# A change to a kernel

A Trainium2 kernel in Tile. Each change is traced through the code before it is run; then its result is given, and at the end why.

## The inputs

From the reference program:

~~~python
D_MODEL = 1024
BATCH = 1
SEQ = 256
DEPTH = 1
GRID_W = 64
CTX_LEN = 256
EPS = 1e-6
S5_WIDTH = D_MODEL
S5_GROUP = 16
S5_GROUPS = S5_WIDTH // S5_GROUP
S5_STATE = 64
S5_DT_MIN = 1e-3
S5_DT_MAX = 1e-1
SSD_WIDTH = 2 * D_MODEL
SSD_HEADDIM = 64
SSD_HEADS = SSD_WIDTH // SSD_HEADDIM
SSD_GROUPS = 8
SSD_HPG = SSD_HEADS // SSD_GROUPS
SSD_STATE = 128
SSD_CONV = 5
SSD_CHUNK = 128
SSD_CONV_DIM = SSD_WIDTH + 2 * SSD_GROUPS * SSD_STATE
SSD_DT_MIN = 1e-3
SSD_DT_MAX = 1e-1
IN_STATE_COLS = S5_WIDTH + SSD_CONV_DIM + 2 * SSD_HEADS
IN_COLS = IN_STATE_COLS + SSD_WIDTH + 2 * D_MODEL
IN_SPLITS = (S5_WIDTH, S5_WIDTH + SSD_CONV_DIM, IN_STATE_COLS, IN_STATE_COLS + SSD_WIDTH, IN_STATE_COLS + SSD_WIDTH + D_MODEL)
N_EXPERTS = 32
TOP_K = 4
D_EXPERT = D_MODEL
SWIGLU_ALPHA = 1.702
SWIGLU_LIMIT = 7.0
MOE_BLOCK = 128
kernel_name = 'hybrid_s5_ssd_moe_dit_block'
~~~

The reference program's inputs, by name, type and shape:

~~~text
x: float32 [1, 256, 1024]
c: float32 [1, 1024]
ctx: float32 [1, 256, 1024]
c_ctx: float32 [1024]
ada_w: float32 [1, 1024, 6144]
ada_b: float32 [1, 6144]
norm_mix_w: float32 [1, 1024]
w_in: float32 [1, 1024, 9280]
s5_lam_re: float32 [1, 2, 64, 64]
s5_lam_im: float32 [1, 2, 64, 64]
s5_log_dt: float32 [1, 2, 64]
s5_b_re: float32 [1, 2, 64, 64, 16]
s5_b_im: float32 [1, 2, 64, 64, 16]
s5_c_re: float32 [1, 2, 64, 16, 64]
s5_c_im: float32 [1, 2, 64, 16, 64]
s5_d: float32 [1, 1024]
s5_glu_w: float32 [1, 1024, 1024]
s5_glu_b: float32 [1, 1024]
ssd_conv_w: float32 [1, 5, 4096]
ssd_conv_b: float32 [1, 4096]
ssd_dt_bias: float32 [1, 2, 32]
ssd_a_log: float32 [1, 2, 32]
ssd_d: float32 [1, 32]
ssd_norm_w: float32 [1, 2048]
w_branch_a: float32 [1, 1024, 1024]
w_branch_b: float32 [1, 2048, 1024]
w_out: float32 [1, 1024, 1024]
norm_ffn_w: float32 [1, 1024]
router_w: float32 [1, 1024, 32]
router_b: float32 [1, 32]
moe_w_gate: float32 [1, 32, 1024, 1024]
moe_b_gate: float32 [1, 32, 1024]
moe_w_up: float32 [1, 32, 1024, 1024]
moe_b_up: float32 [1, 32, 1024]
moe_w_down: float32 [1, 32, 1024, 1024]
moe_b_down: float32 [1, 32, 1024]
final_norm_w: float32 [1024]
~~~

## The kernel

This version passes the check below. Parts that the changes do not touch are left out, as marked.

~~~python
import math
from contextlib import ExitStack
import concourse.bass as bass
import concourse.tile as tile
from concourse import mybir
from concourse.masks import make_identity
F32 = mybir.dt.float32
F32R = mybir.dt.float32r
BF16 = mybir.dt.bfloat16
I32 = mybir.dt.int32
U32 = mybir.dt.uint32
AF = mybir.ActivationFunctionType
ALU = mybir.AluOpType
ET = mybir.EngineType
PSUM = bass.MemoryType.PSUM
DRAM = bass.MemoryType.DRAM
P = 128
D = 1024
KD = D // P
NTOK = 256
EPS = 1e-6
NE = 32
NG = 8
CAP = 64
NBW = 11, 6
NW, NH, NL = 4, 3, 3
LOOK = 2
S5POS = 0, 1, 3, 5
PRIO = dict(gemm=-1, conv=-1, out=0, decay=0, vgen=0, states=0, wgen=0, tables=0, other=-1)
PACE = dict(out=1, decay=1, vgen=1, states=1, wgen=1, tables=1)
NEAR = 100
def bcast(ap, axis, n):
    a = ap.unsqueeze(axis)
    shape = list(a.shape)
    shape[axis] = n
    return a.to_broadcast(shape)
def build(tc, I, out, dbg=None, upto=99):
# ... lines 38 to 42 left out
    const = es.enter_context(tc.tile_pool(name="const", bufs=1))
    dram = es.enter_context(tc.tile_pool(name="dram", bufs=1, space=DRAM))
    ident = const.tile([P, P], F32, name="ident")
    make_identity(nc, ident)
    ones = const.tile([P, P], F32, name="ones")
    pool.memset(ones, 1.0)
    def tri(name, base, cm, step, t=None):
        t = const.tile([P, P], F32, name=name) if t is None else t
        pool.affine_select(out=t, in_=ones, compare_op=ALU.is_ge, fill=0.0, base=base,
                           pattern=[[step, P]], channel_multiplier=cm)
        return t
    triUL = const.tile([P, 2, P], F32, name="triUL")
# ... lines 55 to 58 left out
    epsc = const.tile([P, 1], F32, name="epsc")
    dve.memset(epsc, EPS)
    halfpi = const.tile([P, 1], F32, name="halfpi")
    dve.memset(halfpi, math.pi / 2)
    md = dram.tile([2, 4, 512], F32, name="md")
    def modrow(dst, v):
        act.dma_start(dst, md.rearrange("h j n -> (h j) n")[2 * v:2 * v + 2].rearrange("a n -> (a n)").partition_broadcast(P))
    late = ExitStack()
    L = late.enter_context(tc.tile_pool(name="late", bufs=1))
    W = late.enter_context(tc.tile_pool(name="wstream", bufs=NW))
    H = late.enter_context(tc.tile_pool(name="whi", bufs=NH))
    ps = late.enter_context(tc.tile_pool(name="ps", bufs=1, space=PSUM))
    front = ExitStack()
    F = front.enter_context(tc.tile_pool(name="front", bufs=1, side="right"))
    def mm_ps(name="mm"):
        return ps.tile([P, 512], F32, tag="mm", name=name, bufs=2)
    def aux_ps(name="aux"):
        return ps.tile([P, 512], F32, tag="aux", name=name, bufs=2)
    def s5_ps(name="s5"):
        return ps.tile([P, 512], F32, tag="s5", name=name, bufs=2)
    def y_ps(name="yps"):
        return ps.tile([P, 512], F32, tag=name, name=name, bufs=1)
    cc = F.tile([P, 2, KD], F32, name="cc")
    sp.dma_start(cc, I["ccol"])
    xall = [F.tile([P, D], F32, tag=("R", "et", "rt", "et")[t], name="xall", bufs=1 + t % 2) for t in range(4)]
    for t in range(4):
        act.dma_start(xall[t], (I["xp"], I["ctx"])[t // 2][t % 2 * P:t % 2 * P + P, :])
    s5p = F.tile([P, 3, 64], F32, tag="cv3", name="s5p", bufs=2)
    sp.dma_start(s5p, I["s5p"])
    def param(shape, src, name):
        t = F.tile(shape, F32, name=name)
        pool.dma_start(t, src)
        return t
    adab1 = param([P, 16], I["adab1"], "adab1")
    nmw = param([P, KD], I["nmw"], "nmw")
    wdt = F.tile([P, KD, 64], F32, tag="cv0", name="wdt", bufs=2)
    pool.dma_start(wdt, I["wdt"])
    arow = F.tile([P, 64], F32, tag="cv1", name="arow", bufs=2)
    pool.dma_start(arow, I["alog"].partition_broadcast(P))
    dtb = F.tile([P, 64], F32, tag="cv2", name="dtb", bufs=2)
# ... lines 99 to 105 left out
    s5b = L.tile([P, 2, 64, 16], F32, tag="l8a", name="s5b")
    pool.dma_start(s5b, I["s5b"])
    sil = F.tile([P, 2, KD], F32, name="sil")
    act.activation(sil, cc, AF.Silu)
    scl = F.tile([P, KD, 32], F32, name="scl")
    dve.tensor_copy(scl[:, :, 0:16], bcast(sil[:, 0, :], 2, 16))
    dve.tensor_copy(scl[:, :, 16:32], bcast(sil[:, 1, :], 2, 16))
    ss = F.tile([P, 4], F32, name="ss")
    for t in range(4):
        junk = F.tile([P, D], F32, tag="xw1", name="junk")
        act.activation(junk, xall[t], AF.Square, accum_out=ss[:, t:t + 1])
    rstd = F.tile([P, 4], F32, name="rstd")
    act.activation(rstd, ss, AF.Sqrt, scale=1.0 / D, bias=epsc)
# ... lines 119 to 121 left out
    xT = L.tile([P, KD, 512], F32, tag="ybT", name="xT")
# ... lines 123 to 128 left out
    def s5_discretise():
        lr, li, ld = s5p[:, 0, :], s5p[:, 1, :], s5p[:, 2, :]
        n = [0]
        both = F.tile([P, 32, 64], F32, tag="Y", name="s5small")
        E, small = both[:, 0:18].rearrange("p (a k) g -> p a k g", a=2), both[:, 18:32]
        def t():
            n[0] += 1
            return small[:, n[0] - 1, :]
# ... lines 137 to 145 left out
        act.activation(th, x, AF.Tanh, scale=0.5)
        r8 = F.tile([P, 64], F32, name="r8")
        act.activation(r8, x, AF.Exp, scale=8.0)
        MAGIC = 12582912.0
# ... lines 150 to 160 left out
        act.activation(sn, y, AF.Sin, scale=0.5)
        act.activation(ab, y, AF.Abs, scale=0.5)
        act.activation(cs, ab, AF.Sin, scale=-1.0, bias=halfpi)
        em = ex
        mask = F.tile([P, 64], I32, tag="rot", name="s5mask", bufs=2)
# ... lines 166 to 192 left out
        fri = F.tile([P, 2, 64], F32, tag="adab", name="s5f")
# ... lines 194 to 204 left out
        tw = F.tile([P, 4, 64], F32, tag="dg", name="s5tw")
        def cmul(o0, o1, a0, a1, b, nb):
            w = tw[:, :nb, :]
            ar, ai = E[:, 0, a0:a1, :], E[:, 1, a0:a1, :]
            br, bi = bcast(E[:, 0, b, :], 1, nb), bcast(E[:, 1, b, :], 1, nb)
            dve.tensor_mul(w, ai, bi)
            dve.tensor_mul(E[:, 0, o0:o1, :], ar, br)
            dve.tensor_sub(E[:, 0, o0:o1, :], E[:, 0, o0:o1, :], w)
            dve.tensor_mul(w, ai, br)
            dve.tensor_mul(E[:, 1, o0:o1, :], ar, bi)
            dve.tensor_add(E[:, 1, o0:o1, :], E[:, 1, o0:o1, :], w)
# ... lines 216 to 218 left out
        EP = L.tile([P, 2, 9, 64], F32, name="EP")
        pool.tensor_copy(EP[0:64], E[0:64])
        pool.tensor_copy(EP[64:128], E[64:128, :, ::-1, :])
        root = F.tile([P, 2, 64], F32, name="root")
# ... lines 223 to 244 left out
    s5["Bb"] = F.tile([P, 2, 66, 16], F32, name="Bb")
    pool.memset(s5["Bb"][:, :, 64:66, :], 0.0)
    def matvec(pe, dst, wt, c, k):
        for j in range(4):
            pe.matmul(dst[32 * j:32 * j + 32, c * P:(c + 1) * P], scl[:, k], wt[:, j * P:(j + 1) * P], start=(k == 0), stop=(k == KD - 1))
    def ada_tile(n):
        n %= NW + NH + NL
        if n < NW:
            return W.tile([P, 512], F32, tag="w", name="ada")
        return H.tile([P, 512], F32, tag="hl"[n >= NW + NH], name="ada", bufs=NH if n < NW + NH else NL)
    uh = [L.tile([P, 4, 512], F32R, tag=f"uh{i}", name=f"uh{i}") for i in range(2)]
    ul = [L.tile([P, 4, 512], F32R, tag=f"ul{i}", name=f"ul{i}") for i in range(2)]
    modc = F.tile([P, 2, 2, KD], F32, name="modc")
    sc1 = F.tile([P, 2, KD], F32, name="sc1")
    m1, m1t = aux_ps(), aux_ps()
    for c in range(4):
# ... lines 261 to 264 left out
        r1 = F.tile([P, P], F32, tag="us", name="r1")
# ... lines 266 to 271 left out
        for k in (2 * c, 2 * c + 1):
# ... lines 273 to 278 left out
            dve.tensor_tensor(l_, xT[:, k], h_.bitcast(F32), op=ALU.subtract)
    def mm3(out, a, b, first, last):
        pe.matmul(out, a[0], b[0], start=first, stop=False)
        pe.matmul(out, a[0], b[1], start=False, stop=False)
        pe.matmul(out, a[1], b[0], start=False, stop=last)
    def split(src, lo):
        w = W.tile([P, 512], F32, tag="w", name="w")
        sp.dma_start(w, src)
        hi = H.tile([P, 512], F32R, tag="h", name="hi")
        act.copy(hi, w)
        low = H.tile([P, 512], F32R, tag="l", name="low", bufs=NL)
        lo.tensor_tensor(low, w, hi.bitcast(F32), op=ALU.subtract)
        return hi, low
    U_dram = [dram.tile([P, 8, 64], F32, name=f"U{ct}") for ct in range(8)]
    def column(src, x, n, lo):
        pt = mm_ps()
        nk = src.shape[1]
        for k in range(nk):
            kk = k % 4
            if kk == 0:
                w = split(src[:, k:k + 4].rearrange("p k c -> p (k c)"), lo)
            mm3(pt[:, 0:n], [a[:, kk * P:(kk + 1) * P] for a in w], x(k), k == 0, k == nk - 1)
        return pt
    def ux(n):
        return lambda k: (uh[k // 4][:, k % 4, 0:n], ul[k // 4][:, k % 4, 0:n])
    id16 = F.tile([P, 16], F32, name="id16")
# ... lines 305 to 307 left out
    def ssd_dt():
        act.activation(arow, arow, AF.Exp)
        wdh = H.tile([P, KD, 64], F32R, tag="h", name="wdh")
        act.copy(wdh, wdt)
        wdl = H.tile([P, KD, 64], F32R, tag="l", name="wdl", bufs=NL)
# ... lines 313 to 316 left out
        dtr = F.tile([64, 512], F32, tag="Ut", name="dtr")
# ... lines 318 to 322 left out
        dtt = F.tile([P, 4, 4, 64], F32, tag="et", name="dtt", bufs=2)
        dtt = [dtt[:, i] for i in range(4)] + [F.tile([P, 4, 64], F32, tag="xtok", name="dtq")]
        def tt():
            n[0] += 1
            return dtt[n[0]]
# ... lines 328 to 330 left out
        act.activation(e, e, AF.Exp, scale=-1.0)
# ... lines 332 to 340 left out
        dt = F.tile([P, 4, 64], F32, tag="dg", name="dt")
        dve.scalar_tensor_tensor(dt, q, 2.0, x, op0=ALU.mult, op1=ALU.add)
        dtA = F.tile([P, 4, 64], F32, tag="Cn", name="dtA")
# ... lines 344 to 351 left out
        arows = F.tile([64, 256], F32, tag="us", name="arows")
        act.copy(arows, pr[0:64, 0:256])
        acd = dram.tile([64, 256], F32, name="acd")
        act.dma_start(acd, arows)
        lnd = F.tile([P, 2, 64], F32, name="lnd")
        act.activation(lnd, dt[:, 0:2], AF.Ln)
        acs = F.tile([P, 2, 64], F32, name="acs")
# ... lines 359 to 370 left out
        wend = F.tile([P, 8, 32], F32, name="wend")
# ... lines 372 to 375 left out
    ybT = L.tile([P, 16, 256], F32, tag="ybT", name="ybT")
    gate = {}
    def mixers():
        plan = Plan(nc)
        pe, dve, act, pool, sp = plan.pe, plan.dve, plan.act, plan.pool, plan.sp
        tile_, mark, slot = plan.tile, plan.mark, plan.slot
# ... lines 382 to 384 left out
        def add(kind, src, n, *who):
            cols.append((kind, src, n, who))
# ... lines 387 to 398 left out
        def gemm():
            blocks = [(i, k) for i, c in enumerate(cols) for k in range(0, KD, 4)]
            seq, raw, cut = blocks, {}, {}
            def load(b):
                raw[b] = tile_(W, [P, 512], F32, "w", NW)
                i, k = b
                sp.dma_start(raw[b], cols[i][1][:, k:k + 4].rearrange("p k c -> p (k c)"))
            def parts_of(b):
                w = raw.pop(b)
                yield "act", w, slot("h", NH)
                hi = tile_(H, [P, 512], F32R, "h", NH)
                act.copy(hi, w)
                lo = dve if plan.clock["dve"] + 600 < plan.clock["pool"] + 1200 else pool
                yield lo.name, hi, slot("l", NL)
                low = tile_(H, [P, 512], F32R, "l", NL)
                lo.tensor_tensor(low, w, hi.bitcast(F32), op=ALU.subtract)
                cut[b] = hi, low
            for b in seq[:NW]:
                yield "sp",
                load(b)
            for b in seq[:LOOK]:
                yield from parts_of(b)
            for n, b in enumerate(seq):
                if n + LOOK < len(seq):
                    yield from parts_of(seq[n + LOOK])
                i, k = b
                kind, src, w_, who = cols[i]
                if k == 0:
                    if i >= 2:
                        yield "pe", ("free", i - 2)
                    acc[i] = tile_(ps, [P, 512], F32, "mm", 2, True)
                pt = acc[i][:, 0:w_]
                yield "pe", cut[b][0], cut[b][1]
                w = cut.pop(b)
                for kk in range(4):
                    a = [x[:, kk * P:(kk + 1) * P] for x in w]
                    x = ux(w_)(k + kk)
                    pe.matmul(pt, a[0], x[0], start=(k + kk == 0), stop=False)
                    pe.matmul(pt, a[0], x[1], start=False, stop=False)
                    pe.matmul(pt, a[1], x[0], start=False, stop=(k + kk == KD - 1))
                if k:
                    mark(("col", i))
                plan.at("gemm", n / len(seq))
                if n + NW < len(seq):
                    yield "sp", slot("w", NW)
                    load(seq[n + NW])
        def take(*who):
            i = where[who]
            return i, acc[i], ("col", i)
# ... lines 448 to 477 left out
        def sigmoids():
            for v in range(2):
                n = 4 - 2 * v
                tags = [(F, "et")] * 2 if v == 0 else [(L, "xl")] * 2 + [(L, "mb")] * 2
                for m in range(8):
                    yield "act", ("col", where["gate", v, m]), ("out", NG - 1), AF.Sigmoid
                    if m % n == 0:
                        t_ = tile_(tags[m // n][0], [P, n, 256], F32, tags[m // n][1], 2)
                    i, pt, _ = take("gate", v, m)
                    gate[v, m] = t_[:, m % n]
                    act.activation(gate[v, m], pt[:, 0:256], AF.Sigmoid)
                    mark(("free", i))
# ... lines 490 to 502 left out
        def outer(dst, a, b, negate, name):
            shape = list(dst.shape[2:])
            t1 = tile_(F, [P] + shape, F32, name, 1)
            ee, cc_ = [bcast(x, 3, shape[2]) for x in a], [bcast(x, 2, shape[1]) for x in b]
            dve.tensor_mul(t1, ee[1], cc_[1])
            yield "dve",
            dve.tensor_mul(dst[:, 0], ee[0], cc_[0])
            yield "dve",
            dve.tensor_sub(dst[:, 0], dst[:, 0], t1)
            yield "dve",
            t2 = tile_(F, [P] + shape, F32, name, 1)
            dve.tensor_mul(t2, ee[1], cc_[0])
            yield "dve",
            dve.tensor_mul(dst[:, 1], ee[0], cc_[1])
            yield "dve",
            if negate:
                dve.scalar_tensor_tensor(dst[:, 1], dst[:, 1], -1.0, t2, op0=ALU.mult, op1=ALU.subtract)
            else:
                dve.tensor_add(dst[:, 1], dst[:, 1], t2)
        Vs, Ss = {}, {}
        ys = []
        def vgen():
            for n in range(16):
                g0 = 4 * n
                plan.at("vgen", n / 16)
                if n:
                    yield "dve", ("turned", n - 1)
                V = tile_(F, [P, 2, 4, 16, 8], F32, "V", 1)
                yield "dve",
                yield from outer(V, [Bb[:, ri, g0:g0 + 4, :] for ri in range(2)],
                                 [EP[:, ri, 7::-1, g0:g0 + 4].rearrange("p t g -> p g t") for ri in range(2)], False, "vtv")
                Vs[n] = V
                mark(("V", n))
        tabs = {}
        def tables():
            for qt in range(4):
# ... lines 539 to 541 left out
                T = tile_(F, [P, 2, 16, 34], F32, "T")
                R = tile_(F, [P, 16, 64], F32, "R")
# ... lines 544 to 566 left out
        def states():
            for qt in range(4):
                yield "dve", ("T", qt)
                T, R = tabs.pop(qt)
                Y = tile_(F, [P, 2, 16, 64], F32, "Y")
# ... lines 572 to 619 left out
                S = tile_(L, [P, 2, 16, 32], F32, "l4a")
# ... lines 621 to 633 left out
        def outputs():
            for qt in range(4):
# ... lines 636 to 645 left out
                sd = dram.tile([16, 4, 4, 240], F32, name=f"strip{qt}")
# ... lines 647 to 681 left out
                def apply(b):
                    yield "pe", ("S", qt)
                    for ri in range(2):
                        for j in range(4):
                            pe.matmul(yb[32 * j:32 * j + 32, b * P:(b + 1) * P], Ss[qt][:, ri, 4 * j + b],
                                      Wts[b][:, ri, j].rearrange("p t h -> p (t h)"),
                                      start=(b == 0 and ri == 0), stop=False, skip_group_check=True)
# ... lines 689 to 729 left out
        cv = {}
        def conv(first):
            for n in range(first, 4 * NG, 2):
                g, i = n // 4, n % 4
# ... lines 734 to 751 left out
        def gates_z():
            for g in range(NG):
                for i in range(2):
                    yield ("act", ("col", where["ssd", g, 4 + i]), AF.Silu) + ((("out", g - 2),) if g > 1 else ())
                    if i == 0:
                        zt = cv[g, 4] = tile_(F, [P, 2, 256], F32, "zt", 2)
                    c, pt, _ = take("ssd", g, 4 + i)
                    act.activation(zt[:, i, :], pt[:, 0:256], AF.Silu)
                    mark(("free", c))
                mark(("z", g))
# ... lines 762 to 783 left out
        def aux():
            return tile_(ps, [P, 512], F32, "aux", 2, True)
        def ssd():
            for g in range(NG):
                plan.at("out", g / NG)
                h4 = slice(4 * g, 4 * g + 4)
                def scale(dst, src, i):
                    dve.tensor_tensor(dst.rearrange("p a (h c) -> p a h c", h=4), src.rearrange("p a (h c) -> p a h c", h=4),
                                      bcast(wend[:, i:i + 2, h4], 3, 64), op=ALU.mult)
                def tokens(s_):
                    px = aux()
                    for c_ in range(2):
                        for i in range(2):
                            pe.transpose(px[:, c_ * 256 + i * P:c_ * 256 + (i + 1) * P], cv[g, i][:, s_, c_ * P:(c_ + 1) * P], ident)
                    return px.rearrange("p (c x) -> p c x", c=2)
# ... lines 799 to 806 left out
                BT = cv[g, 2]
# ... lines 808 to 814 left out
                CT = cv[g, 3]
# ... lines 816 to 846 left out
                for d_ in range(2):
# ... lines 848 to 853 left out
                    for m_ in range(2):
                        yield "pe", et, rt, pv
                        for i in range(2):
                            for c_ in range(2):
                                cl = slice(c_ * P, (c_ + 1) * P)
                                for hh in range(2):
# ... lines 860 to 862 left out
                                    else:
                                        lhs, rhs = pv[:, d_, (c_ if d_ == 0 else 1 - c_), 64 * h:64 * h + 64], rt[:, h, cl]
                                    pe.matmul(py[64 * hh:64 * hh + 64, i * 256 + c_ * P:i * 256 + (c_ + 1) * P], lhs, rhs,
                                              start=(d_ == 0 and m_ == 0 and i == 0 and c_ == 0), stop=(d_ == 1 and m_ == 1),
                                              skip_group_check=True)
                    mark(("used", 2 * g + d_))
                yield "dve", py
                yv = tile_(L, [P, 2, 256], F32, "mb", 2)
                for i in range(2):
                    dve.scalar_tensor_tensor(yv[:, i], cv[g, i][:, 0], ssdd[:, 2 * g + i:2 * g + i + 1], py[:, i * 256:(i + 1) * 256],
                                             op0=ALU.mult, op1=ALU.add)
                yield "dve", ("z", g)
# ... lines 875 to 884 left out
                rs = tile_(F, [P, 2], F32, "rs", 2)
                act.activation(rs, pn[:, 0:2], AF.Sqrt, scale=1.0 / 256, bias=epsc)
                yield "dve", rs
                dve.reciprocal(rs, rs)
# ... lines 889 to 898 left out
        plan.add(gemm(), "gemm")
        for first in range(2):
            plan.add(conv(first), "conv")
        plan.add(inputs(), "other")
        plan.add(modulations(), "other")
# ... lines 904 to 911 left out
        plan.run()
        return plan, ys[0]
    ssd_dt()
    for q4 in range(4):
# ... lines 916 to 921 left out
    def parts(name, tags, src):
        if len(tags) > 1:
            h_, l_ = (L.tile([P, 8, 256], F32R, tag=tags[i], name=name + "hl"[i]) for i in range(2))
        else:
            both = L.tile([P, 2, 8, 256], F32R, tag=tags[0], name=name)
            h_, l_ = both[:, 0], both[:, 1]
        for i in range(4):
            o = slice(2 * i, 2 * i + 2)
            act.copy(h_[:, o], src[:, o])
            dve.tensor_tensor(l_[:, o], src[:, o], h_[:, o].bitcast(F32), op=ALU.subtract)
        return lambda k: (h_[:, k], l_[:, k])
    yx = parts("y", ("uh0", "uh1"), yT)
    yah = L.tile([P, 8, 256], F32R, tag="ul0", name="yah")
    yal = L.tile([P, 8, 256], F32R, tag="ul1", name="yal")
    for m in range(8):
        pt = column(I["glu"][m], yx, 256, lo_late)
        sg = F.tile([P, 256], F32, tag=("us", "Ut")[m % 2], name="sg")
        act.activation(sg, pt[:, 0:256], AF.Sigmoid, bias=glub[:, m:m + 1])
        dve.tensor_mul(sg, yT[:, m], sg)
        act.copy(yah[:, m], sg)
        dve.tensor_tensor(yal[:, m], sg, yah[:, m].bitcast(F32), op=ALU.subtract)
    mT = L.tile([P, 8, 256], F32, tag="l8a", name="mT")
# ... lines 944 to 949 left out
    keep = es.enter_context(tc.tile_pool(name="keep", bufs=1, side="right", reuse_waits="tile"))
    h2 = keep.tile([P, 2, D], F32, name="h2")
    bst = [keep.tile([96, D], BF16, name=f"bst{i}") for i in range(3)]
    oneh = keep.tile([96, NE], BF16, name="oneh")
    for s_ in range(3):
        dve.tensor_copy(oneh[32 * s_:32 * s_ + 32, :], ident[32 * s_:32 * s_ + 32, 32 * s_:32 * s_ + 32])
    for i in range(3):
        bt = L.tile([96, D], F32, tag="bt", name="mbias")
# ... lines 958 to 966 left out
    BW = es.enter_context(tc.tile_pool(name="moew", bufs=NBW[0], side="right", reuse_waits="tile"))
# ... lines 968 to 975 left out
    gm = L.tile([P, D], F32, tag="l4a", name="gm")
    modrow(gm, 0)
    for h in range(4):
        wt = [split(I["wo"][h][:, 2 * i:2 * i + 2].rearrange("p k c -> p (k c)"), lo_late) for i in range(4)]
        hs = slice(256 * h, 256 * h + 256)
        xlat = L.tile([P, 2, 256], F32, tag="xl", name="xlat", bufs=2)
# ... lines 982 to 992 left out
    M = es.enter_context(tc.tile_pool(name="moe", bufs=1, reuse_waits="tile"))
    experts.more = es.enter_context(tc.tile_pool(name="moew2", bufs=NBW[1], reuse_waits="tile"))
    moe(tc, I, out, dbg, M, BW, ident, ones, triUs, epsc, modrow, h2, oneh, bst, experts)
    es.close()
LOG = None
class Plan:
    SETS = {AF.Silu: 1, AF.Exp: 2, AF.Sqrt: 3, AF.Sigmoid: 4, AF.Gelu_apprx_tanh: 5}
    def __init__(self, nc):
        self.clock = dict.fromkeys(("pe", "dve", "act", "pool", "sp", "dma"), 0.0)
        self.ready, self.used, self.slots, self.psum = {}, {}, {}, set()
        self.last, self.table, self.streams, self.writer, self.pos = 0.0, 0, [], {}, {}
        self.pe, self.dve, self.act, self.pool, self.sp = (
            Planned(self, name, eng) for name, eng in
            (("pe", nc.tensor), ("dve", nc.vector), ("act", nc.scalar), ("pool", nc.gpsimd), ("sp", nc.sync)))
    def tile(self, pool, shape, dt, tag, bufs=1, psum=False):
        t = pool.tile(shape, dt, tag=tag, name=tag, bufs=bufs)
        self.ready[t.name] = self.slot(tag, bufs)
        self.slots.setdefault(tag, []).append(t.name)
        if psum:
            self.psum.add(t.name)
        return t
    def slot(self, tag, bufs):
        of = self.slots.get(tag, [])
        return self.used.get(of[-bufs], 0.0) if len(of) >= bufs else 0.0
    def mark(self, name):
        self.ready[name] = self.last
    def add(self, stream, prio):
        self.streams.append((prio, stream))
    def when(self, step):
        eng, *needs = step
        t = self.clock[eng]
        for n in needs:
            if isinstance(n, (int, float)):
                t = max(t, n)
            elif isinstance(n, tuple):
                if n not in self.ready:
                    return None
                t = max(t, self.ready[n])
            elif isinstance(n, AF):
                t += 1300 * (self.SETS.get(n, self.table) != self.table)
            else:
                t = max(t, self.ready.get(key(n), 0.0))
        return t
    def run(self):
        live = []
        for name, gen in self.streams:
            step = next(gen, None)
            if step is not None:
                live.append([name, gen, step])
        while live:
            times = [self.when(e[2]) for e in live]
            first = min(t for t in times if t is not None)
            eng = live[times.index(first)][2][0]
            among = [e for e, t in zip(live, times) if t is not None and t <= first + NEAR and e[2][0] == eng]
            e = min(among, key=self.rank)
            e[2] = next(e[1], None)
            if e[2] is None:
                live.remove(e)
    def at(self, name, fraction):
        self.pos[name] = fraction
    def rank(self, e):
        name = e[0]
        return PRIO[name] + PACE.get(name, 0) * (self.pos.get(name, 0) - self.pos.get("gemm", 0))
def key(x):
    return getattr(x, "tensor", x).name
class Planned:
    def __init__(self, plan, name, eng):
        self.plan, self.name, self.eng = plan, name, eng
    def __getattr__(self, op):
        fn, plan, name = getattr(self.eng, op), self.plan, self.name
        def call(*args, **kw):
            aps = [a for a in (*args, *kw.values()) if hasattr(a, "shape")]
            out, ins = aps[0], aps[1:]
            n = math.prod(out.shape[1:])
            start = max([plan.clock[name]] + [plan.ready.get(key(a), 0.0) - 60 * (plan.writer.get(key(a)) == name) for a in aps])
            if op == "dma_start":
                plan.clock[name] = start + 60
                plan.clock["dma"] = max(plan.clock["dma"], start + 500) + max(math.prod(out.shape) * 4 / 360, 450)
                end = plan.clock["dma"] + 1600
            else:
                cost = self.cost(op, args, kw, out, ins, n)
                end = plan.clock[name] = start + cost
                end += 60
            for a in aps:
                plan.used[key(a)] = max(plan.used.get(key(a), 0.0), end)
            plan.ready[key(out)] = end
            plan.writer[key(out)] = name if op != "dma_start" else None
            plan.last = end
            r = fn(*args, **kw)
            if LOG is not None: LOG.append((name, start, end, op, key(out), r))
            return r
        return call
    def cost(self, op, args, kw, out, ins, n):
        plan, name = self.plan, self.name
        if name == "pe":
            wide = ins[0]
            m = math.prod(wide.shape[1:])
            part = 0.25 if m <= 32 else 0.5 if m <= 64 else 1
            if op == "transpose":
                return 109 * wide.shape[0] / P
            return max(n, 16) * (4 if ins[1].dtype == F32 else 1) * 0.42 * part
        if name == "act":
            f = next((a for a in args if isinstance(a, AF)), None)
# ... lines 1096 to 1102 left out
        if op == "reciprocal":
            return 63 + 6.3 * n
        fast = op in ("tensor_copy", "tensor_scalar") and not any(key(a) in plan.psum for a in (out, *ins))
        return 63 + (0.52 if fast else 1.05) * n
def rms_rows(nc, pl, src, epsc, name):
    T = src.shape[1]
    ss = pl.tile([P, T], F32, name=name + "ss")
    for t in range(T):
        junk = pl.tile([P, D], F32, tag="xe", name=name + "junk", bufs=2)
        nc.scalar.activation(junk, src[:, t], AF.Square, accum_out=ss[:, t:t + 1])
    nc.scalar.activation(ss, ss, AF.Sqrt, scale=1.0 / D, bias=epsc)
    nc.vector.reciprocal(ss, ss)
    return ss
class Shared:
    def __init__(self, M, pst):
        self.M, self.pst, self.got = M, pst, {}
    def sb(self, tag, cols, bufs=1, dt=F32):
        if tag not in self.got:
            self.got[tag] = self.M.tile([P, cols], dt, tag=tag, name=tag, bufs=bufs)
        return self.got[tag]
    def ps(self, key, tag, bufs):
        if key not in self.got:
            self.got[key] = self.pst(tag, bufs)
        return self.got[key]
def moe(tc, I, out, dbg, M, BW, ident, ones, triUs, epsc, modrow, h2, oneh, bst, load):
    nc = tc.nc
    dve, act, pe, pool, sp = nc.vector, nc.scalar, nc.tensor, nc.gpsimd, nc.sync
    es = ExitStack()
    ps = es.enter_context(tc.tile_pool(name="moeps", bufs=1, space=PSUM, reuse_waits="tile"))
    def pst(tag, bufs):
        return ps.tile([P, 512], F32, tag=tag, name="p_" + tag, bufs=bufs)
    nfw = M.tile([P, D], F32, tag="ye", name="nfw", bufs=1)
    act.dma_start(nfw, I["nfw"].partition_broadcast(P))
    wsc = M.tile([P, D], F32, tag="gf", name="wsc", bufs=1)
    modrow(wsc, 2)
    dve.scalar_tensor_tensor(wsc, wsc, 1.0, nfw, op0=ALU.add, op1=ALU.mult)
    shf = M.tile([P, D], F32, tag="ye", name="shf", bufs=1)
    modrow(shf, 1)
    r = rms_rows(nc, M, h2, epsc, "f")
    xf = load.more.tile([P, 2, D], F32, tag="w", name="xf")
    xh = M.tile([P, 2, D], F32R, tag="xh", name="xh")
    xl = M.tile([P, 2, D], F32R, name="xl")
# ... lines 1145 to 1148 left out
    rw = M.tile([P, KD, NE], F32, tag="oST", name="rw")
    act.dma_start(rw, I["rw"])
    rb = M.tile([P, NE], F32, name="rb")
    act.dma_start(rb, I["rb"].partition_broadcast(P))
    xfT = []
    for k in range(0, KD, 2):
        pt = pst("gu", 2)
        for kk in range(2):
            for t in range(2):
                pe.transpose(pt[:, kk * 256 + t * P:kk * 256 + (t + 1) * P], xf[:, t, (k + kk) * P:(k + kk + 1) * P], ident)
        if k % 4 == 0:
            xfT.append(M.tile([P, 4, 256], F32, tag="xe", name="xfT", bufs=2))
        act.copy(xfT[k // 4][:, k % 4:k % 4 + 2].rearrange("p k t -> p (k t)"), pt)
    plT = pst("t", 2)
    for k in range(KD):
        pe.matmul(plT[0:NE, 0:256], rw[:, k], xfT[k // 4][:, k % 4], start=(k == 0), stop=(k == KD - 1))
    lgT = M.tile([NE, 256], F32, tag="oSg", name="lgT")
    act.copy(lgT, plT[0:NE, 0:256])
    pl = pst("t", 2)
    for t in range(2):
        pe.transpose(pl[:, t * NE:(t + 1) * NE], lgT[:, t * P:(t + 1) * P], ident[0:NE, 0:NE])
    lg = M.tile([P, 2, NE], F32, name="lg")
    dve.tensor_tensor(lg, pl[:, 0:2 * NE].rearrange("p (t e) -> p t e", t=2), bcast(rb, 1, 2), op=ALU.add)
    dbg("lg", lg)
    for t in range(2):
        act.copy(xh[:, t], xf[:, t])
        pool.tensor_tensor(xl[:, t], xf[:, t], xh[:, t].bitcast(F32), op=ALU.subtract)
    iot = M.tile([P, NTOK], F32, name="iot")
    pool.iota(iot, pattern=[[1, NTOK]], base=0, channel_multiplier=0, allow_small_or_imprecise_dtypes=True)
    v8 = M.tile([P, 2, 8], F32, name="v8")
    i8 = M.tile([P, 2, 8], U32, name="i8")
    i8f = M.tile([P, 2, 8], F32, name="i8f")
    ge = M.tile([P, 2, 4], F32, name="ge")
    nm = M.tile([P, 2], F32, name="nm")
    sm = M.tile([P, 2], F32, name="sm")
    gate = M.tile([P, 2, NE], F32, name="gate")
    sel = M.tile([P, 2, NE], F32, name="sel")
# ... lines 1186 to 1190 left out
    oh = M.tile([P, 2, 4, NE], F32, tag="oxu", name="oh")
# ... lines 1192 to 1197 left out
    dve.reciprocal(sm, sm)
    pr = pst("t", 2)
    pe.matmul(pr[:, 0:NE], triUs, sel[:, 0], start=True, stop=True)
    pe.matmul(pr[:, NE:2 * NE], triUs, sel[:, 1], start=True, stop=False)
# ... lines 1202 to 1204 left out
    posm = M.tile([P, 2, NE], F32, name="posm")
# ... lines 1206 to 1208 left out
    pos3 = M.tile([P, 2, NE // 2, 3], F32, name="pos3")
# ... lines 1210 to 1218 left out
    cnt = M.tile([1, NE], I32, name="cnt")
# ... lines 1220 to 1222 left out
    gf = M.tile([P, D], F32, tag="gf", name="gf")
    modrow(gf, 3)
    wts = load.wts
    def gemm(dst, e, i, lhs, c):
        nq = P // c
        n = D // nq
        for q in range(nq):
            pe.matmul(dst[c * q:c * q + c, 0:n], oneh[:, e:e + 1].to_broadcast([96, c]), bst[i][:, n * q:n * q + n],
                      start=True, stop=False)
        for k in range(KD):
            for q in range(nq):
                w, o = wts[e, i, (k * D + n * q) // load.unit], (k * D + n * q) % load.unit
                pe.matmul(dst[c * q:c * q + c, 0:n], lhs(k), w[:, o:o + n], start=False, stop=(k == KD - 1))
    def swiglu(pg, pu, g_, s_, u_):
        dve.tensor_scalar(g_, pg, 7.0, None, op0=ALU.min)
        sg = act.activation(s_, g_, AF.Sigmoid, scale=1.702)
        dve.tensor_scalar(u_, pu, -7.0, 7.0, op0=ALU.max, op1=ALU.min)
        dve.scalar_tensor_tensor(u_, u_, 1.0, g_, op0=ALU.add, op1=ALU.mult)
        return sg, dve.tensor_mul(u_, u_, s_)
    class Pair:
        def __init__(self, e0):
            self.e0 = e0
            S = self.S = M.tile([P, 2, 3, CAP], F32R, tag="S", name="S", bufs=2)
            dve.tensor_tensor(S, bcast(bcast(iot[:, 0:CAP], 1, 3), 1, 2), bcast(pos3[:, :, e0 // 2], 3, CAP), op=ALU.is_equal)
            self.Xe = M.tile([P, KD, P], F32, tag="xe", name="xe", bufs=2)
            for k0 in range(0, KD, 4):
                pt = pst("t", 2)
                for k in range(4):
                    n = 0
                    for t in range(2):
                        for x in (xh, xl):
                            pe.matmul(pt[:, k * P:(k + 1) * P], x[:, t, (k0 + k) * P:(k0 + k + 1) * P],
                                      S[:, t, 0:2].rearrange("p j s -> p (j s)"), start=(n == 0), stop=(n == 3))
                            n += 1
                act.copy(self.Xe[:, k0:k0 + 4].rearrange("p k s -> p (k s)"), pt)
        def slots(self):
            S, e0 = self.S.bitcast(F32), self.e0
            pt = pst("t", 2)
            for o in range(2):
                for t in range(2):
                    pe.transpose(pt[:, (2 * o + t) * P:(2 * o + t + 1) * P], S[:, t, o:o + 2].rearrange("p j s -> p (j s)"), ident)
            self.ST = M.tile([P, 2, 2, P], F32, tag="ST", name="ST", bufs=1)
            act.copy(self.ST.rearrange("p o t c -> p (o t c)"), pt)
            pg = pst("t", 2)
            for o in range(2):
                for t in range(2):
                    pe.matmul(pg[:, 2 * o:2 * o + 2], S[:, t, o:o + 2].rearrange("p j s -> p (j s)"), gate[:, t, e0:e0 + 2],
                              start=(t == 0), stop=(t == 1))
            self.gs = M.tile([P, 2, 2], F32, tag="gs", name="gs", bufs=2)
            dve.tensor_copy(self.gs.rearrange("p o j -> p (o j)"), pg[:, 0:4])
            self.y = M.tile([P, 2, 512], F32, tag="ye", name="ye")
        def inner(self, j):
            e = self.e0 + j
            pg, pu = pst("gu", 2), pst("gu", 2)
            def xe(k):
                return self.Xe[:, k, j * CAP:(j + 1) * CAP]
            gemm(pg, e, 0, xe, CAP)
            gemm(pu, e, 1, xe, CAP)
            g_, s_, u_ = (M.tile([P, 512], F32, tag=n, name=n) for n in ("ag", "as", "au"))
            self.u = u_
            return swiglu(pg, pu, g_, s_, u_)
        def outer(self, j):
            e = self.e0 + j
            u_ = self.u
            pa = pst("t", 2)
            for q in range(4):
                pe.transpose(pa[:, q * P:(q + 1) * P], u_[:, q * P:(q + 1) * P], ident)
            aT = M.tile([P, 4, 2, CAP], F32, tag="aT", name="aT")
            act.copy(aT.rearrange("p a b s -> p (a b s)"), pa)
            if j == 0:
                self.slots()
            py = pst("y", 2)
            for q in range(2):
                pe.matmul(py[64 * q:64 * q + 64], oneh[:, e:e + 1].to_broadcast([96, CAP]), bst[2][:, 512 * (q ^ j):512 * (q ^ j) + 512],
                          start=True, stop=False)
            for k in range(KD):
                for q in range(2):
                    c = k * D + 512 * (q ^ j)
                    pe.matmul(py[64 * q:64 * q + 64], aT[:, k % 4, k // 4], wts[e, 2, c // load.unit][:, c % load.unit:c % load.unit + 512],
                              start=False, stop=(k == KD - 1))
            for nh in range(2):
                rows = slice(64 * (nh ^ j), 64 * (nh ^ j) + 64)
                dve.scalar_tensor_tensor(self.y[rows, nh], py[rows], self.gs[rows, nh, j:j + 1], gf[rows, 512 * nh:512 * nh + 512],
                                         op0=ALU.mult, op1=ALU.mult)
        def scatter(self, t):
            for nh in range(2):
                pc = pst("sc", 2)
                pe.matmul(pc, self.ST[:, nh, t], self.y[:, nh], start=True, stop=True)
                ya = h2[:, t, 512 * nh:512 * nh + 512]
                dve.tensor_add(ya, ya, pc)
    def extra_in(e, base, c, T):
        nq = P // c
        n = D // nq
        nb = n // P
        S = T.sb("oS", 128).rearrange("p (t s) -> p t s", t=2)[:, :, 0:c]
        Sg = T.sb("oSg", 256).rearrange("p (t q s) -> p t q s", t=2, q=nq)
        i_ = iot[:, base:base + c]
        for t in range(2):
            dve.tensor_scalar(S[:, t], i_, posm[:, t, e:e + 1], None, op0=ALU.is_equal)
        for t in range(2):
            dve.tensor_scalar(Sg[:, t], bcast(i_, 1, nq), posm[:, t, e:e + 1], gate[:, t, e:e + 1], op0=ALU.is_equal, op1=ALU.mult)
        pt = T.ps("t0", "t", 2)
        m = 0
        for t in range(2):
            for x in (xh, xl):
                for q in range(nq):
                    pe.matmul(pt[c * q:c * q + c, 0:n], S[:, t], x.bitcast(F32)[:, t, n * q:n * q + n], start=(m == 0), stop=(m == 3))
                m += 1
        xt = T.sb("oaT", 512)[:, 0:n]
        act.copy(xt, pt[:, 0:n])
        pt = T.ps("t1", "t", 2)
        for b in range(nb):
            pe.transpose(pt[:, b * P:(b + 1) * P], xt[:, b * P:(b + 1) * P], ident)
        xu = T.sb("oxu", 512)[:, 0:n]
        act.copy(xu, pt[:, 0:n])
        Xe = xu.rearrange("p (b q s) -> p b q s", b=nb, q=nq)
        pg, pu = T.ps("g", "gu", 2), T.ps("u", "gu", 2)
        gemm(pg, e, 0, lambda k: Xe[:, k % nb, k // nb], c)
        gemm(pu, e, 1, lambda k: Xe[:, k % nb, k // nb], c)
        pt = T.ps("t0", "t", 2)
        for t in range(2):
            pe.transpose(pt[:, t * P:(t + 1) * P], Sg[:, t].rearrange("p q s -> p (q s)"), ident)
        ST = T.sb("oST", 256)
        act.copy(ST, pt[:, 0:256])
        g_, s_ = (T.sb(nm_, 512)[:, 0:n] for nm_ in ("ag", "as"))
        swiglu(pg[:, 0:n], pu[:, 0:n], g_, s_, xu)
    def extra_out(e, c, T, Tp, after=()):
        nq = P // c
        n = D // nq
        nb = n // P
        ST, u_ = T.sb("oST", 256), T.sb("oxu", 512)
        pa = Tp.ps("t1", "t", 2)
        for b in range(nb):
            pe.transpose(pa[:, b * P:(b + 1) * P], u_[:, b * P:(b + 1) * P], ident)
        aT = T.sb("oaT", 512)[:, 0:n]
        first = [act.copy(aT, pa[:, 0:n])]
        aT = aT.rearrange("p (b q s) -> p b q s", b=nb, q=nq)
        py = Tp.ps("t0", "t", 2)
        gemm(py, e, 2, lambda k: aT[:, k % nb, k // nb], c)
        ys = u_[:, 0:n]
        for q in range(nq):
            o = slice(c * q, c * q + c)
            first.append(dve.tensor_mul(ys[o], py[o, 0:n], gf[o, n * q:n * q + n]))
        for a, b in zip(first, after):
            tc.add_manual_dep(a.ins, b.ins.name, mybir.DependencyInfo(mybir.DependencyClass.NoSync, mybir.DependencyReason.DATA), reason="order")
        per = 512 // n
        banks = [Tp.ps(*b, 2) for b in (("sc0", "sc"), ("sc1", "sc"), ("t1", "t"), ("t0", "t"))]
        for t0 in range(0, 2, per):
            for t in range(t0, t0 + per):
                for q in range(nq):
                    o = slice(c * q, c * q + c)
                    pe.matmul(banks[t0 * nq + q][:, (t - t0) * n:(t - t0 + 1) * n], ST[o, t * P:(t + 1) * P], ys[o], start=True, stop=True)
            for q in range(nq):
                ya = h2[:, t0:t0 + per, n * q:n * q + n]
                dve.tensor_add(ya, ya, banks[t0 * nq + q].rearrange("p (t n) -> p t n", t=per))
    engs = [ET.PE, ET.Activation, ET.DVE]
    def overflow(e, n, rest, T):
        if not rest:
            return
        base, c = rest[0]
        with tc.If(n > base):
            overflow(e, n, rest[1:], T)
            extra_in(e, base, c, T)
            if base > CAP:
                extra_out(e, c, T, T)
    pair = Pair(0)
    last = None
    for e in range(NE):
        load.until(e + 1, sum(NBW))
        n = nc.values_load(cnt[0:1, e:e + 1], engines=engs, min_val=0, max_val=NTOK)
        T = Shared(M, pst)
        overflow(e, n, [(CAP, 32), (96, 32), (128, 64), (192, 64)], T)
        after = pair.inner(e % 2)
        this = pair
        if e % 2 == 0 and last:
            for t in range(2):
                last.scatter(t)
        if e % 2 and e + 1 < NE:
            last, pair = pair, Pair(e + 1)
        with tc.If(n > CAP):
            extra_out(e, 32, T, Shared(M, pst), after)
        this.outer(e % 2)
    ss = M.tile([P, 2], F32, name="oss")
    act.activation(ss, epsc.to_broadcast([P, 2]), AF.Sqrt)
    fnw = M.tile([P, D], F32, tag="xe", name="fnw", bufs=2)
    act.dma_start(fnw, I["fnw"].partition_broadcast(P))
    for t in range(2):
        pair.scatter(t)
        junk = M.tile([P, D], F32, tag="xe", name="junk", bufs=2)
        act.activation(junk, h2[:, t], AF.Square, accum_out=ss[:, t:t + 1])
        act.activation(ss[:, t:t + 1], ss[:, t:t + 1], AF.Sqrt, scale=1.0 / D, bias=epsc)
        dve.reciprocal(ss[:, t:t + 1], ss[:, t:t + 1])
        dve.scalar_tensor_tensor(h2[:, t], h2[:, t], ss[:, t:t + 1], fnw, op0=ALU.mult, op1=ALU.mult)
        sp.dma_start(out[t * P:(t + 1) * P, :], h2[:, t])
    es.close()
class Loads:
    def __init__(self, nc, I, BW, unit):
        self.nc, self.I, self.BW, self.unit = nc, I, BW, unit
        self.wts, self.n = {}, 0
        self.per = KD * D // unit
        self.order = [(e, i, u) for e in range(NE) for i in range(3) for u in range(self.per)]
    def until(self, e, ahead):
        while self.n < min(3 * self.per * (e - 1) + ahead, len(self.order)):
            e_, i, u = self.order[self.n]
            self.n += 1
            pool = self.BW if (self.n - 1) % sum(NBW) < NBW[0] else self.more
            w = pool.tile([P, self.unit], F32, tag="w", name="mw")
            src = self.I[("mg", "mu", "md")[i]][e_].rearrange("p k n -> p (k n)")
            self.nc.sync.dma_start(w, src[:, u * self.unit:(u + 1) * self.unit])
            self.wts[e_, i, u] = w
def layout(inp):
    import numpy as np
    def c(a):
        return np.ascontiguousarray(a)
    A = {}
# ... lines 1438 to 1450 left out
    def tiles(cols):
        return wi[:, :, cols].reshape(KD, P, -1, P).transpose(2, 1, 0, 3)
# ... lines 1453 to 1462 left out
    def q(a):
        return a.transpose(0, 2, 1).reshape(P, 64)
# ... lines 1465 to 1476 left out
    def wtile(w, nk, cols):
        return c(w.reshape(nk, P, -1, cols).transpose(2, 1, 0, 3))
# ... lines 1479 to 1491 left out
def kernel(**inputs):
# ... lines 1493 to 1497 left out
    I = {k[3:]: nc.dram_tensor(k, v.shape, mybir.dt.from_np(v.dtype), kind="ExternalInput").ap()
         for k, v in arrays.items()}
    out = nc.dram_tensor("out", (NTOK, D), F32, kind="ExternalOutput").ap()
    with tile.TileContext(nc) as tc:
        build(tc, I, out)
    r = run_bass_kernel_spmd(nc, [arrays], core_ids=[0])
# ... lines 1504 to 1506 left out
~~~

## The check

Each version is built for the chip and then run in the instruction-level simulator with its race detector on. The run must end, and the outputs must be finite and agree with the reference within bounds. A version can fail by a data race, a semaphore race, a deadlock, NaN or inf, wrong values, a read of memory that it has not written, or a refusal by the build. The simulator fills memory that was never written with NaN and refuses most reads of bytes that still belong to an earlier tile. Tile gives a tile its slot at its first write; tiles of one tag take their slots in the order in which the code first writes them, while other ready work may be reordered; a deadlock over slots is found when the kernel is built. The race detector takes semaphore waits and drains, with what follows from them, as order. Queue order serves between TensorE's matmuls and transposes, except in the row-tile case below; on another engine it does not order a compute instruction's write after an earlier compute instruction's read, whatever the distance. It also counts as data races, when nothing orders them, two engines on one PSUM bank and 32-partition quadrant, reads included; two matmuls from different row tiles of one tiling mode into one bank and quadrant; and two Pool instructions in which different Q7 cores both read or both write the same 16 partitions, the cores being counted from each operand's start partition. A wait on an engine's compute instruction covers its earlier compute instructions. Most reads of SBUF or PSUM bytes last written under another tensor's name are refused, padding included.

## Change 1, to the kernel above

~~~diff
--- before.py
+++ after.py
@@ -1115,15 +1115,15 @@
     return ss
 class Shared:
     def __init__(self, M, pst):
-        self.M, self.pst, self.got = M, pst, {}
+        self.M, self.pst, self.got, self.banks = M, pst, {}, {}
     def sb(self, tag, cols, bufs=1, dt=F32):
         if tag not in self.got:
             self.got[tag] = self.M.tile([P, cols], dt, tag=tag, name=tag, bufs=bufs)
         return self.got[tag]
     def ps(self, key, tag, bufs):
-        if key not in self.got:
-            self.got[key] = self.pst(tag, bufs)
-        return self.got[key]
+        if key not in self.banks:
+            self.banks[key] = self.pst(tag, bufs)
+        return self.banks[key]
 def moe(tc, I, out, dbg, M, BW, ident, ones, triUs, epsc, modrow, h2, oneh, bst, load):
     nc = tc.nc
     dve, act, pe, pool, sp = nc.vector, nc.scalar, nc.tensor, nc.gpsimd, nc.sync
@@ -1300,9 +1300,11 @@
                     c = k * D + 512 * (q ^ j)
                     pe.matmul(py[64 * q:64 * q + 64], aT[:, k % 4, k // 4], wts[e, 2, c // load.unit][:, c % load.unit:c % load.unit + 512],
                               start=False, stop=(k == KD - 1))
+            self.py = py
+        def scale(self, j):
             for nh in range(2):
                 rows = slice(64 * (nh ^ j), 64 * (nh ^ j) + 64)
-                dve.scalar_tensor_tensor(self.y[rows, nh], py[rows], self.gs[rows, nh, j:j + 1], gf[rows, 512 * nh:512 * nh + 512],
+                dve.scalar_tensor_tensor(self.y[rows, nh], self.py[rows], self.gs[rows, nh, j:j + 1], gf[rows, 512 * nh:512 * nh + 512],
                                          op0=ALU.mult, op1=ALU.mult)
         def scatter(self, t):
             for nh in range(2):
@@ -1346,27 +1348,25 @@
         act.copy(ST, pt[:, 0:256])
         g_, s_ = (T.sb(nm_, 512)[:, 0:n] for nm_ in ("ag", "as"))
         swiglu(pg[:, 0:n], pu[:, 0:n], g_, s_, xu)
-    def extra_out(e, c, T, Tp, after=()):
+    def extra_out(e, c, T):
         nq = P // c
         n = D // nq
         nb = n // P
         ST, u_ = T.sb("oST", 256), T.sb("oxu", 512)
-        pa = Tp.ps("t1", "t", 2)
+        pa = T.ps("t1", "t", 2)
         for b in range(nb):
             pe.transpose(pa[:, b * P:(b + 1) * P], u_[:, b * P:(b + 1) * P], ident)
         aT = T.sb("oaT", 512)[:, 0:n]
-        first = [act.copy(aT, pa[:, 0:n])]
+        act.copy(aT, pa[:, 0:n])
         aT = aT.rearrange("p (b q s) -> p b q s", b=nb, q=nq)
-        py = Tp.ps("t0", "t", 2)
+        py = T.ps("t0", "t", 2)
         gemm(py, e, 2, lambda k: aT[:, k % nb, k // nb], c)
         ys = u_[:, 0:n]
         for q in range(nq):
             o = slice(c * q, c * q + c)
-            first.append(dve.tensor_mul(ys[o], py[o, 0:n], gf[o, n * q:n * q + n]))
-        for a, b in zip(first, after):
-            tc.add_manual_dep(a.ins, b.ins.name, mybir.DependencyInfo(mybir.DependencyClass.NoSync, mybir.DependencyReason.DATA), reason="order")
+            dve.tensor_mul(ys[o], py[o, 0:n], gf[o, n * q:n * q + n])
         per = 512 // n
-        banks = [Tp.ps(*b, 2) for b in (("sc0", "sc"), ("sc1", "sc"), ("t1", "t"), ("t0", "t"))]
+        banks = [T.ps(*b, 2) for b in (("sc0", "sc"), ("sc1", "sc"), ("t1", "t"), ("t0", "t"))]
         for t0 in range(0, 2, per):
             for t in range(t0, t0 + per):
                 for q in range(nq):
@@ -1376,32 +1376,35 @@
                 ya = h2[:, t0:t0 + per, n * q:n * q + n]
                 dve.tensor_add(ya, ya, banks[t0 * nq + q].rearrange("p (t n) -> p t n", t=per))
     engs = [ET.PE, ET.Activation, ET.DVE]
-    def overflow(e, n, rest, T):
-        if not rest:
-            return
-        base, c = rest[0]
-        with tc.If(n > base):
-            overflow(e, n, rest[1:], T)
-            extra_in(e, base, c, T)
-            if base > CAP:
-                extra_out(e, c, T, T)
+    levels = (CAP, 32), (96, 32), (128, 64), (192, 64)
+    def deeper(e, n, rest, T):
+        if rest:
+            base, c = rest[0]
+            with tc.If(n > base):
+                extra_in(e, base, c, T)
+                extra_out(e, c, T)
+                deeper(e, n, rest[1:], T)
     pair = Pair(0)
     last = None
     for e in range(NE):
+        this = pair
         load.until(e + 1, sum(NBW))
         n = nc.values_load(cnt[0:1, e:e + 1], engines=engs, min_val=0, max_val=NTOK)
         T = Shared(M, pst)
-        overflow(e, n, [(CAP, 32), (96, 32), (128, 64), (192, 64)], T)
-        after = pair.inner(e % 2)
-        this = pair
+        this.inner(e % 2)
         if e % 2 == 0 and last:
             for t in range(2):
                 last.scatter(t)
         if e % 2 and e + 1 < NE:
             last, pair = pair, Pair(e + 1)
         with tc.If(n > CAP):
-            extra_out(e, 32, T, Shared(M, pst), after)
+            extra_in(e, *levels[0], T)
         this.outer(e % 2)
+        with tc.If(n > CAP):
+            T.banks = {}
+            extra_out(e, 32, T)
+            deeper(e, n, levels[1:], T)
+        this.scale(e % 2)
     ss = M.tile([P, 2], F32, name="oss")
     act.activation(ss, epsc.to_broadcast([P, 2]), AF.Sqrt)
     fnw = M.tile([P, D], F32, tag="xe", name="fnw", bufs=2)
~~~

### Trace

1. The hunks, in order.
- `Shared` gains a second dictionary: `ps` stores PSUM tiles in `self.banks`, while `sb` keeps `self.got`.
- `Pair.outer` ends at `self.py = py`. The two `scalar_tensor_tensor` go to a new `scale(j)`, which writes `self.y` (tag "ye") from a "y" bank, `gs` and `gf`.
- `extra_out` loses `Tp` and `after`, with the `add_manual_dep` edges, and takes all banks from `T`.
- `overflow` (deepest level first) becomes `deeper` (shallowest first, in then out at each level). `levels` holds the four pairs.
- In the loop, `this = pair` moves up. Level 0's `extra_in` goes in one `If` after `inner`, the scatter and `Pair(e + 1)`. After `outer`, a second `If` resets `T.banks`, runs level 0's `extra_out` and then `deeper`. `scale` follows.

2. Is any bank used under a stale name after the split dictionary? In the first `If` at e=0, `extra_in` takes t0, t1 (tag "t") and g, u (tag "gu"). The last accesses are the `act.copy(ST, pt[:, 0:256])` read of t0, the `act.copy(xu, pt[:, 0:n])` read of t1 and the `swiglu` reads of g and u, all inside that `If`. `T.banks = {}` then makes the second `If` take new tiles: t1 for `pa`, t0 for `py`, then sc0 and sc1. Each is written by PE before it is read. Without the reset, t0 and t1 would stay live across `outer`, whose `pa` and the `slots` tiles need "t" as well. With it, nothing of tag "t" is held across `outer`, so that reset line disposes of the slot cycle.

3. Slot order per PSUM tag, e=0. "gu": two of `inner`, two of the first `If`, two of the `deeper` levels, then `inner` of e=1. "t": first `If` t0, t1; `outer`'s `pa`; `slots`' `pt`, `pg`; second `If` t1, t0. "sc": sc0, sc1 in the second `If`. "y": `py`, with two buffers. At e=1, `Pair(2)` adds two "t" tiles ahead of the first `If`; at e=2, the scatter adds four "sc" tiles, each freed by its `tensor_add`. The second `If` holds at most two t, two sc and two gu while `self.py` holds one y. No tile held across it has a tag that it needs. The eight banks therefore suffice, and first-write order equals code order.

4. Do the SBUF tiles in `T.got` survive from the first `If` to the second? `oST` and `oxu` are written in `extra_in` and read in `extra_out`. Between them run `outer` and, for even e, `slots`, which allocate "aT", "ST", "gs" and "ye". None is oST, oxu, oS, oSg or oaT; the earlier owners `rw`, `lgT` and `oh` lie before the loop. The tags "ag" and "as" are shared with `inner`, one buffer each: `inner(e)` writes and reads its own, `T`'s pair follows, and `deeper` reuses it. The next claimant is `inner(e + 1)`, after the second `If`. `self.u` has tag "au", which `T` never asks for, so `outer` still finds it intact.

5. The level order is reversed: does a later level read columns that only an earlier one wrote, or the reverse? Level 0 has c=32, nq=4, n=256, nb=2. It writes `oaT[:, 0:256]`, `oxu[:, 0:256]`, 64 columns of oS, and oSg 2·4·32=256. Level 128 has c=64, nq=2, n=512, nb=4; it writes oaT and oxu 0:512 and oS 2·64=128 before reading them, through `act.copy(xt, ...)`, `act.copy(xu, ...)` and the `tensor_scalar`s. The tile sizes are the arguments 128, 256 and 512, so the first caller's smaller c does not shrink them. Both partition splits cover all 128 rows.

6. Could a deeper level overwrite level 0's `oST` or `oxu` before its output? Formerly `overflow(e, n, rest[1:], T)` ran before level 0's `extra_in` for that reason. Now `extra_out(e, 32, T)` stands before `deeper(e, n, levels[1:], T)`, and inside `deeper` the in, out, recursion sequence keeps the same property. With n=200 the slots 64-95, 96-127, 128-191 and 192-255 each contribute once. The additions into `h2` only change order. The values hold.

7. Banks inside `deeper`. Level 96 reuses t0, which level 0 filled as `banks[3]` and DVE read in `tensor_add`. The new matmuls into t0 must wait for that read, and Tile tracks it within the one tile. For row tiles: with c=32, per=2, row group q writes only `banks[q]`; with c=64, per=1, `banks[t0 * nq + q]` gives 0, 1, 2, 3. No bank receives two row groups in one pass, and a DVE read or an ACT copy separates a bank's successive uses. In a shared bank the second `start=True` (columns 256:512) clears bits, not data, as the Trainium skill's PSUM page states; the first half is already complete.

8. `scale`. `self.py`'s "y" bank stays untouched by both `If`s. For j=0 it writes rows 0:64 of nh=0 and 64:128 of nh=1; for j=1, the other halves. At e=1 `this` was taken before `last, pair = pair, Pair(e + 1)`, so `this.scale(1)` fills pair 0. The scatter at e=2 reads it, and `slots` at e=2 allocates the next "ye" afterwards. At e=31 no new pair is made, and the final `pair.scatter(t)` follows `scale(1)`. All of `y` is written before each scatter.

9. Weights. `deeper` now reads expert e's mg, mu and md tiles after `outer`. With `sum(NBW)` = 17 slots, the passing code needs a whole expert's tiles loaded; `load.unit` is not printed, but 2048 (per=4, 12 tiles) fits `xf`'s 2048 columns under tag "w". `until(e + 1, 17)` then loads up to 12e+16, displacing tiles up to 12e-1, those of expert e-1. Those were last read in the preceding iteration, so a reload waits only on earlier code.

10. Removed edges and engine limits. The `add_manual_dep` calls were `NoSync` ordering hints; no data wait goes with them. Everything under the `If`s runs on PE, ACT or DVE, matching `engs`; no Pool or DMA instruction enters. `n` was already used by two separate `If`s, and nesting still reaches four levels. `extra_in(e, *levels[0], T)` matches its signature, and both `extra_out` calls match theirs.

11. Weighing. No fault appeared. The riskiest new access is level 0's read of `oST` and `oxu` across `outer`, closed by the absence of those tags in `outer` and `slots` and by `extra_out` preceding `deeper`. Next is the held `self.py`, closed by its separate "y" tag. What remains is unseen builder behaviour for tiles last used in a nested `If`. The forecast is a pass.

Verdict before the run: it passes the check (chance of passing: 83 in 100).

### Result

The version passed the check.

## Why change 1 passed

A near version deadlocked:

~~~text
DeadlockException: Deadlock detected!
Tile oaT_9302 (needed by I-9278, BassTileConditionalBlock from kernel.py::1383) is waiting for a slot of tag 'oaT' (without tag= or offset=, a tile's tag is its name) of pool 'moe' (bufs=1); all of that tag's slots are held by oaT_9085.
If the tiles on a line above must be live at the same time, raise bufs= for their tag or give some of them another tag.
  line 1504, in kernel: with tile.TileContext(nc) as tc:
~~~

From that version to this one (the hunks that bear on the fault; 3 others are left out):

~~~diff
--- before.py
+++ after.py
@@ -1116,5 +1116,5 @@
 class Shared:
     def __init__(self, M, pst):
-        self.M, self.pst, self.got = M, pst, {}
+        self.M, self.pst, self.got, self.banks = M, pst, {}, {}
     def sb(self, tag, cols, bufs=1, dt=F32):
         if tag not in self.got:
@@ -1122,7 +1122,7 @@
         return self.got[tag]
     def ps(self, key, tag, bufs):
-        if key not in self.got:
-            self.got[key] = self.pst(tag, bufs)
-        return self.got[key]
+        if key not in self.banks:
+            self.banks[key] = self.pst(tag, bufs)
+        return self.banks[key]
 def moe(tc, I, out, dbg, M, BW, ident, ones, triUs, epsc, modrow, h2, oneh, bst, load):
     nc = tc.nc
@@ -1383,5 +1383,5 @@
             with tc.If(n > base):
                 extra_in(e, base, c, T)
-                extra_out(e, c, T, T)
+                extra_out(e, c, T)
                 deeper(e, n, rest[1:], T)
     pair = Pair(0)
@@ -1402,7 +1402,7 @@
         this.outer(e % 2)
         with tc.If(n > CAP):
-            Tp = Shared(M, pst)
-            extra_out(e, 32, T, Tp)
-            deeper(e, n, levels[1:], Shared(M, pst))
+            T.banks = {}
+            extra_out(e, 32, T)
+            deeper(e, n, levels[1:], T)
         this.scale(e % 2)
     ss = M.tile([P, 2], F32, name="oss")
~~~

Within one expert, level 0 and every deeper level need the same single-buffer SBUF tags (`oaT`, `oxu`, `oST` and the rest), because `sb` defaults to `bufs=1`. The second `If` runs `extra_out(e, 32, T)` on tiles that the first `If` wrote, then the deeper levels. That works because `deeper(e, n, levels[1:], T)` passes the same `T`: `if tag not in self.got` returns the existing tile, and no second slot is asked for. The PSUM banks must be renewed, since tag "t" has two and `outer` needs them. So `banks` is split from `got`, and `T.banks = {}` drops only the banks.

The near version passed `deeper` a fresh `Shared(M, pst)`, whose empty `got` made `extra_in` ask for a second `oaT`. The message shows it: oaT_9302, needed by I-9278, the conditional block at the near version's `with tc.If(n > base)`, waits while oaT_9085 holds the only slot. oaT_9085 is likely `T`'s tile, used by `extra_out` in the enclosing `If`. A Tile `If` is scheduled as one unit, so likely that tile could not be released before the nested block. The rule, from the message: tiles that must be live together need more slots or separate tags; this version shares one tile instead. No program was built from the near version.

On a chip. No chip run of this version is shown, and a pass in the simulator leaves that open.

The trace in hindsight. The forecast was right. Step 2 decides the PSUM half: keeping t0 and t1 across `outer` would exhaust the two "t" buffers, and the reset avoids that. Step 4 settles that `T`'s SBUF tiles survive `outer`, and step 6 that level 0's output precedes reuse. The place where the near version broke, a second claim of a `bufs=1` SBUF tag inside the second `If`, was not named; the trace never says that the one `T` in `deeper` is what prevents it.

Recounted: 17 weight slots, four "sc" tiles per scatter pair, `banks[3]` being t0, eight banks. Step 9 rested on a guessed `load.unit`. The pass settles step 11's doubt about nested blocks for this build only.

To carry over. When per-iteration scratch is spread over several conditional blocks, check for each tag with one buffer that nested levels get the existing tile rather than a new one. Renew the PSUM tiles whose slots code between the blocks needs, provided each is written again before it is read.
